# A change to a kernel

A Trainium2 kernel in raw Bass. Each change is traced through the code before it is run; then its result is given, and at the end why.

## The inputs

From the reference program:

~~~python
D_MODEL = 1024
BATCH = 1
SEQ = 128
DEPTH = 1
DEC_BATCH = 1
DEC_SEQ = 512
PAST_LEN = 128
GRID_W = 64
D_CONV = D_MODEL // 2
CONV_GROUPS = 8
CONV_WIDTH = 3
GLA_HEADS = 4
GLA_DV = (D_MODEL - D_CONV) // GLA_HEADS
GLA_DK = GLA_DV // 2
GLA_DK_TOT = GLA_HEADS * GLA_DK
GLA_DV_TOT = GLA_HEADS * GLA_DV
GLA_LOW_RANK = 16
GLA_TAU = 16.0
GLA_CHUNK = 64
N_EXPERTS = 16
EC_CAPACITY_FACTOR = 2
D_EXPERT = 1024
N_MOD = 6
EPS = 1e-6
SPLIT_SIZES = (D_CONV, D_CONV, D_CONV, GLA_DK_TOT, GLA_DK_TOT, GLA_DV_TOT, GLA_DV_TOT, 2 * GLA_LOW_RANK)
P_TOT = 3 * D_CONV + 2 * GLA_DK_TOT + 2 * GLA_DV_TOT + 2 * GLA_LOW_RANK
kernel_name = "hybrid_conv_gla_ec_moe_diffusion_step"
_drawn_inputs = setup_inputs
def setup_inputs(seed: int = 0) -> dict:
    key = jax.random.key(seed)
    ks = jax.random.split(key, 24)
    nrm = lambda k, shape, s: jax.random.normal(k, shape, jnp.float32) * s
    D = D_MODEL
    return {
        "x_prompt": nrm(ks[0], (BATCH, SEQ, D), 1.0),
        "x_sample": nrm(ks[1], (DEC_BATCH, DEC_SEQ, D), 1.0),
        "state_gla_fwd": nrm(ks[2], (DEC_BATCH, DEPTH, GLA_HEADS, GLA_DK, GLA_DV), 0.5),
        "state_gla_bwd": nrm(ks[3], (DEC_BATCH, DEPTH, GLA_HEADS, GLA_DK, GLA_DV), 0.5),
        "c": nrm(ks[4], (DEC_BATCH, D), 1.0),
        "c_ctx": nrm(ks[5], (D,), 1.0),
        "w_mod": nrm(ks[6], (DEPTH, D, N_MOD * D), 0.5 * D ** -0.5),
        "b_mod": nrm(ks[7], (DEPTH, N_MOD * D), 0.02),
        "g_norm1": 1.0 + nrm(ks[8], (DEPTH, D), 0.02),
        "g_norm2": 1.0 + nrm(ks[9], (DEPTH, D), 0.02),
        "w_in": nrm(ks[10], (DEPTH, D, P_TOT), D ** -0.5),
        "w_conv": nrm(ks[11], (DEPTH, CONV_WIDTH, D_CONV), CONV_WIDTH ** -0.5),
        "b_conv": nrm(ks[12], (DEPTH, D_CONV), 0.02),
        "w_a_up_f": nrm(ks[13], (DEPTH, GLA_LOW_RANK, GLA_DK_TOT), GLA_LOW_RANK ** -0.5),
        "b_a_f": 1.0 + nrm(ks[14], (DEPTH, GLA_DK_TOT), 0.5),
        "w_a_up_b": nrm(ks[15], (DEPTH, GLA_LOW_RANK, GLA_DK_TOT), GLA_LOW_RANK ** -0.5),
        "b_a_b": 1.0 + nrm(ks[16], (DEPTH, GLA_DK_TOT), 0.5),
        "g_gla_norm": 1.0 + nrm(ks[17], (DEPTH, GLA_HEADS, GLA_DV), 0.02),
        "w_out": nrm(ks[18], (DEPTH, D, D), D ** -0.5),
        "w_router": nrm(ks[19], (DEPTH, D, N_EXPERTS), D ** -0.5),
        "w_gate": nrm(ks[20], (DEPTH, N_EXPERTS, D, D_EXPERT), D ** -0.5),
        "w_up": nrm(ks[21], (DEPTH, N_EXPERTS, D, D_EXPERT), D ** -0.5),
        "w_down": nrm(ks[22], (DEPTH, N_EXPERTS, D_EXPERT, D), D_EXPERT ** -0.5),
        "g_final": 1.0 + nrm(ks[23], (D,), 0.02),
    }
def setup_inputs(seed=0):
    import zlib
    import numpy as np
    out = dict(_drawn_inputs(seed))
    spreads = {}
    factors = {'state_gla_fwd': 8.0,
     'state_gla_bwd': 8.0,
     'g_norm2': 7.779,
     'b_conv': 8.0,
     'g_gla_norm': 8.0,
     'g_final': 2.898}
    for name, (base, spread) in spreads.items():
        noise = np.random.default_rng([zlib.crc32(name.encode()), seed]).standard_normal(out[name].shape)
        drawn = base * np.exp(spread * noise) if base else spread * noise
        out[name] = __import__('jax').numpy.asarray(drawn.astype(out[name].dtype))
    for name, factor in factors.items():
        out[name] = (out[name] * factor).astype(out[name].dtype)
    return out
~~~

## The kernel

This version passes the check below. Parts that the changes do not touch are left out, as marked.

~~~python
from contextlib import ExitStack
import concourse.bass as bass
from concourse import mybir
F32 = mybir.dt.float32
F32R = mybir.dt.float32r
U32 = mybir.dt.uint32
I32 = mybir.dt.int32
ALU = mybir.AluOpType
ACT = mybir.ActivationFunctionType
AX = mybir.AxisListType
P = 128
D = 1024
KC = D // P
T_LAT, T_CTX = 512, 128
T = T_LAT + T_CTX
NT = T // P
# ... lines 17 to 19 left out
H, DK, DV = 4, 64, 128
C = 64
NCH, NCH_LAT = T // C, T_LAT // C
LR = 16
TAU = 16.0
E = 16
CAP_L, CAP_C = 2 * T_LAT // E, 2 * T_CTX // E
SLOTS = CAP_L + CAP_C
NMOD = 6
EPS = 1e-6
P_TOT = 3 * 512 + 2 * H * DK + 2 * H * DV + 2 * LR
R_BMOD, R_G1, R_G2, R_C, R_CONV, R_BCONV, R_GLA, R_BA = 0, 48, 56, 64, 80, 92, 96, 100
R_ALL = 104
# ... lines 33 to 45 left out
R_KD = R_QD + 10240
R_KST = R_KD + 10240
# ... lines 48 to 54 stand in the diff
W_XR = W_HI + 16384
B_XS = A_P2
B_XT = B_XS + 8192
# ... lines 58 to 68 left out
B_GFC = B_GFL + 2048
B_ADD = B_GFC + 1024
# ... lines 71 to 79 stand in the diff
    jobs += ["xb0", "xb1", "mod7", "xb2", "modT7", "xb3"]
    jobs += ["og0", "og1", "mod8", "og2", "modT8", "og3"]
    jobs += [f"kv{n}" for n in KV_ORDER]
    jobs += ["g1_0", "g1_1", "att0", "att1", "mod9", "modT9"]
    jobs += ["o0", "att2", "o1", "att3", "oT0", "o2", "att4", "oT1", "o3", "oT2", "o4", "oT3", "oT4"]
    jobs += ["wo0", "wo1", "x2T0", "wo2", "lg0", "x2T1", "mod10", "wo3", "lg1", "modT10", "x2T2", "wo4", "x2T3", "lg2",
             "mod11", "x2T4", "lg3", "lg4", "modT11", "pT", "g2_0", "g2_1", "ixT", "pcT"]
# ... lines 87 to 95 stand in the diff
CHUNK_JOBS = {"qk": ("q0", "q1", "k0", "k1"), "v": ("v4",) * 4,
              **{name: tuple(f"{name}{j}" for j in range(4)) for name in ("xc", "xv", "xb", "og")}}
def unit_place(name):
    n = UNITS.index(name)
    return PLACES[n], PLACES[:n].count(PLACES[n])
def last_job(unit):
    return CHUNK_JOBS[unit][3] if unit in CHUNK_JOBS else "wo4" if unit[:2] == "wo" else unit
def job(name):
    return JOBS.index(name)
def build(nc, x_prompt, x_sample, s_fwd, s_bwd, c, c_ctx, w_mod, b_mod, g_norm1, g_norm2, w_in, w_conv, b_conv,
# ... lines 106 to 108 left out
    with ctx:
        def at(name, offset, shape, dt=F32):
            return nc.alloc_sbuf_tensor_at(name, shape, dt, offset=offset)
        def sem(name):
            return ctx.enter_context(nc.semaphore(name))
# ... lines 114 to 123 left out
        ident = small("ident", [P, P])
        param = small("param", [P, R_ALL])
        mod = small("mod", [P, NMOD * KC, 2])
        scale1 = small("scale1", [P, KC, 2])
        scale2 = small("scale2", [P, KC, 2])
# ... lines 129 to 138 left out
        last = small("last", [P, 6, 2])
        logits = small("logits", [P, NT, E])
        w_router_sb = small("w_router_sb", [P, KC, E])
# ... lines 142 to 150 left out
        kd = at("kd", R_KD, [P, H, T])
        ksT = at("ksT", R_KST, [P, NT, H, P])
        v_sb = at("v_sb", R_V, [P, NT, H * DV])
        att_sb = [at("att_sb0", R_HLO + 16384, [P, 2, H, P]), at("att_sb1", R_ALOW, [P, 2, H, P])]
        w_hi = at("w_hi", W_HI, [P, KC, 512], F32R)
# ... lines 156 to 161 stand in the diff
        yT_lo = at("yT_lo", W_YT, [P, KC, T], F32R)
        yT_hi = at("yT_hi", R_V, [P, 2, KC, P], F32R)
# ... lines 164 to 174 left out
        mod_rows = at("mod_rows", A_G2B + 2048, [P, 2, 512])
# ... lines 176 to 183 left out
        xT = at("xT", B_XT, [P, 2, KC, 96])
# ... lines 185 to 207 left out
        hn = nc.dram_tensor("hn", [T, D], F32, kind="Internal").ap()
        sum_l = nc.dram_tensor("sum_l", [T_LAT, D], F32, kind="Internal").ap()
        sum_c = nc.dram_tensor("sum_c", [T_CTX + PAD, D], F32, kind="Internal").ap()
        xs_square = at("xs_square", RING + (6 * (E - 1) + 6) % RING_SLOTS * SLOT, [P, 2, D])
        pairs = [ctx.enter_context(nc.psum_tensor(f"pair{i}", [P, 2 * 512], F32)) for i in range(4)]
        names = """job_done prm_in tail_in st_in const_ready mask_ready param_ready silu_ready o_sum o_mean o_root
            silu_zero decay_zero modrow_ready mod_sum mod_ready scale_ready ss_ready mean_ready root_ready
            xr_ready hT_low hT_high raw_even raw_odd hT_hi_ready hT_ready whi_ready wlo_ready yThi_ready yTlo_ready alow_ready qk_first qk_second abs_ready min_ready softplus_ready cum_ready
            exp_b_ready exp_mb_ready dec_ready diff_ready exp_d_ready ks_ready ksT_ready v_sb_ready xc_ready
            u_ready conv_mid conv_ready ya_ready og_act og_ready kv_ready state_step att_ready o_sq o_norm
            yb_ready g1_ready g2_ready wo_half wo_read x2_ready h2_low h2_high lg_ready exp_ready
            smax_ready probs_ready probsT_ready selr_ready idx_ready state_out fin_state dve_chain act_chain
            pool_chain gu_used dl_done d_used xTp_done xT_lat xT_ctx xT_zero gul_done silu_lat silu_ctx act_l_ready
            act_c_ready aTp_l aTp_c aT_ready aTc_ready yl_ready yc_ready yl_added yc_added sums_in
            left_in last_ready last_sq last_sum last_mean last_root last_out tables_ready pad_ready
            fss_ready fmean_ready froot_ready gfin_in fin_ready fin_out""".split()
        (job_done, prm_in, tail_in, st_in, const_ready, mask_ready, param_ready, silu_ready, o_sum, o_mean, o_root,
         silu_zero, decay_zero, modrow_ready, mod_sum, mod_ready, scale_ready, ss_ready, mean_ready, root_ready,
         xr_ready, hT_low, hT_high, raw_even, raw_odd, hT_hi_ready, hT_ready, whi_ready, wlo_ready, yThi_ready, yTlo_ready, alow_ready, qk_first, qk_second, abs_ready, min_ready, softplus_ready, cum_ready,
         exp_b_ready, exp_mb_ready, dec_ready, diff_ready, exp_d_ready, ks_ready, ksT_ready, v_sb_ready, xc_ready,
         u_ready, conv_mid, conv_ready, ya_ready, og_act, og_ready, kv_ready, state_step, att_ready, o_sq,
# ... lines 229 to 232 left out
         left_in, last_ready, last_sq, last_sum, last_mean, last_root, last_out, tables_ready, pad_ready,
# ... lines 234 to 247 stand in the diff
            read_by[f"att{t}"] = [(att_ready, 2 * (t + 1))]
            read_by[f"o{t}"] = [(o_sq, t + 1), (o_norm, t + 1)]
            read_by[f"oT{t}"] = [(yb_ready, t + 1)]
            read_by[f"wo{t}"] = [(wo_read, 2 * t + 2)]
            read_by[f"x2T{t}"] = [(h2_low, t + 1), (h2_high, t + 1)]
            read_by[f"lg{t}"] = [(lg_ready, t + 1)]
        for i, n in enumerate(("q0", "q1", "k0", "k1")):
            read_by[n] = [(qk_first, i + 1), (qk_second, i + 1)]
# ... lines 256 to 263 left out
        for i, n in enumerate(KV_ORDER):
            read_by[f"kv{n}"] = [(kv_ready, i + 1)]
        for v in range(2):
            read_by[f"g1_{v}"] = [(g1_ready, v + 1)]
            read_by[f"g2_{v}"] = [(g2_ready, v + 1)]
        def vec(t):
            return 0 if t < NT - 1 else 1
        def rounded(unit):
            return wo_hi[int(unit[2])] if unit[:2] == "wo" else w_hi
# ... lines 273 to 286 stand in the diff
            return ap.rearrange("p (s n) -> p s n", s=2)
        gate_ps, up_ps = pairs[0][:, 0:512], pairs[0][:, 512:1024]
        ctx_ps, sc_ps = pairs[1][:, 0:512], pairs[1][:, 512:1024]
        y_ps = [pairs[3][:, 0:512], pairs[3][:, 512:1024]]
        rows_l, rows_c = (r.rearrange("t (b n) -> (t b) n", b=b) for r, b in ((sum_l, 2), (sum_c, 4)))
        def xT_ps(kk):
            o = kk // 4 * 512 + kk % 4 * SLOTS
            return pairs[2][:, o:o + SLOTS]
        block = ctx.enter_context(nc.Block())
        @block.sync
        def _(sp):
            def load_unit(n):
                name = UNITS[n]
                place, turns = unit_place(name)
                if turns:
                    last = max(i for i in range(n) if PLACES[i] == place)
                    sp.wait_ge(job_done, job(last_job(UNITS[last])) + 1)
                if name.startswith("mod"):
                    src = w_mod[0, :, 512 * int(name[3:]):512 * (int(name[3:]) + 1)]
                elif name.startswith("wo"):
                    src = w_out[0, :, 512 * int(name[2:]):512 * (int(name[2:]) + 1)]
                else:
                    src = w_in[0, :, IN_COLS[name]:IN_COLS[name] + 512]
                sp.dma_start(p1w[place][:, :, :], src.rearrange("(k p) n -> p k n", p=P)).then_inc(p1_full[place], 16)
            sp.dma_start(param_rows[R_C:R_C + KC, :], c[0].rearrange("(r p) -> r p", p=P)).then_inc(prm_in, 16)
            sp.dma_start(param_rows[R_C + KC:R_C + 2 * KC, :], c_ctx.rearrange("(r p) -> r p", p=P)).then_inc(prm_in, 16)
# ... lines 313 to 327 stand in the diff
                             ).then_inc(tail_in, 16)
# ... lines 329 to 335 stand in the diff
            sp.dma_start(states[DK:P, NCH_LAT - 1, :, :], s_bwd[0, 0].rearrange("h d v -> d h v")).then_inc(st_in, 16)
            for n in range(UNITS.index("wo0"), len(UNITS) - 2):
                load_unit(n)
            sp.wait_ge(fin_state, 1)
            sp.dma_start(new_f[0, 0].rearrange("h d v -> d h v"), final_state[0:DK, :, :]).then_inc(state_out, 16)
            sp.dma_start(new_b[0, 0].rearrange("h d v -> d h v"), final_state[DK:P, :, :]).then_inc(state_out, 16)
            def load_expert(e, k):
                for u in range(6):
                    half = u // 2 if u < 4 else u - 4
                    w = (w_gate, w_up)[u % 2] if u < 4 else w_down
                    n = 6 * k + u
                    if n >= RING_SLOTS:
                        if u < 2:
                            sp.wait_ge(d_used, 2 * e - 3 + u)
                        else:
                            sp.wait_ge(gu_used, 2 * e - 1 + (u - 2) // 2)
                    elif n == 0:
                        sp.wait_ge(yb_ready, NT)
                        load_unit(len(UNITS) - 2)
                        load_unit(len(UNITS) - 1)
                        sp.wait_ge(job_done, job("mod10") + 1)
                    elif n == 1:
                        sp.wait_ge(job_done, job("wo4") + 1)
                    elif n == P1_SLOTS[3]:
                        sp.wait_ge(job_done, job("mod11") + 1)
                    elif n == 4:
                        sp.wait_ge(job_done, job("lg3") + 1)
                    elif n == 6:
                        sp.wait_ge(xs_full[0], 16)
                    elif n == 7:
                        sp.wait_ge(state_out, 32)
                        sp.wait_ge(idx_ready, 2)
                    rows = slice(half * 512, (half + 1) * 512)
# ... lines 369 to 373 left out
            sp.dma_start(gfin[:, :], g_final.partition_broadcast(P)).then_inc(gfin_in, 16)
            load_expert(E - 1, E - 1)
            sp.wait_ge(yl_added, 16 * (E - 1))
            sp.wait_ge(yc_added, 16 * (E - 1))
            for t in range(NT):
                sp.dma_start(x_sb[:, t, :], sum_l[tile(t), :] if t < NT - 1 else sum_c[0:P, :]).then_inc(sums_back[t], 16)
            for t in range(NT):
                sp.wait_ge(fin_ready, t + 1)
                dst = y_sample[0, tile(t), :] if t < NT - 1 else y_prompt[0]
                sp.dma_start(dst, x_sb[:, t, :]).then_inc(fin_out, 16)
            sp.wait_ge(fin_out, 16 * NT)
            sp.wait_ge(last_out, 32)
        @block.gpsimd
        def _(pool):
# ... lines 388 to 397 left out
            g.affine_select(out=ident[:, :], in_=ident[:, :], compare_op=ALU.not_equal, fill=1.0, base=0,
                            pattern=[[-1, P]], channel_multiplier=1).then_inc(const_ready, 1)
            g.memset(w_decay[:, :, :], 0.0).then_inc(decay_zero, 1)
            link(g.memset(scan_mask[:, :], 1.0))
            g.memset(scan_mask[0:DK, 0:T:C], 0.0).then_inc(mask_ready, 1)
            g.memset(scan_mask[DK:P, C - 1:T:C], 0.0).then_inc(mask_ready, 1)
            pool.wait_ge(mask_ready, 2)
# ... lines 405 to 407 left out
            g.memset(keep_f[0:C, C:P], 0.0).then_inc(mask_ready, 1)
            pool.wait_ge(mask_ready, 3)
# ... lines 410 to 412 left out
            g.memset(keep_b[C:P, 0:C], 0.0).then_inc(mask_ready, 1)
            pool.wait_ge(mask_ready, 4)
            pool.wait_ge(job_done, job("og3") + 1)
            for b in range(2):
                g.memset(att_sb[b][:, :, :, :], 0.0).then_inc(mask_ready, 1)
            pool.wait_ge(mask_ready, 6)
            pool.wait_ge(job_done, job("wo4") + 1)
# ... lines 420 to 465 left out
        def _(act):
# ... lines 467 to 478 left out
            ):
                act.dma_start(param_rows[r0:r0 + src.shape[0], :], src).then_inc(prm_in, 16)
            act.wait_ge(param_ready, 1)
            act.wait_ge(silu_zero, 1)
            a.activation(silu_c[:, :, 0:2].rearrange("p k v -> p v k"),
                         param[:, R_C:R_C + 2 * KC].rearrange("p (v k) -> p v k", v=2), ACT.Silu
# ... lines 485 to 497 stand in the diff
                    act.wait_ge(ss_ready, t - 1)
# ... lines 499 to 522 stand in the diff
                                       scale=scale1[:, k, v:v + 1])
                ins.then_inc(raw_odd, 1)
# ... lines 525 to 538 stand in the diff
                    ins = a.activation(split(dst[d * DK:(d + 1) * DK, 2 * int(name[1]), :]), halves(pp[0:DK, :]), ACT.Copy)
                ins.then_inc(qk_first, 1)
            def decay(h):
# ... lines 542 to 544 left out
                a.activation(split(work_b[:, :]), halves(pp), ACT.Abs, bias=param[:, R_BA + h:R_BA + h + 1]
# ... lines 546 to 560 left out
            def values(t):
                pp = result(act, f"v{t}")
                a.activation(v_sb[:, t, :], pp[:, 0:512], ACT.Copy).then_inc(v_sb_ready, 1)
            def conv_input(j):
                pp = result(act, f"xc{j}")
                a.activation(split(u_sb[:, j, :]), halves(pp), ACT.Copy).then_inc(xc_ready, 1)
# ... lines 567 to 594 left out
            def centre_tap(j):
                act.wait_ge(u_ready, j + 1)
                a.activation(yT[:, j, :], u_sb[:, j, :], ACT.Identity,
                             scale=param[:, R_CONV + CH + j:R_CONV + CH + j + 1],
                             bias=param[:, R_BCONV + j:R_BCONV + j + 1]).then_inc(conv_mid, 1)
# ... lines 600 to 619 left out
            def gate_row(name, v, dst, ready):
                pp = result(act, name)
                a.activation(dst[:, v, :], pp[:, :], ACT.Copy).then_inc(ready, 1)
# ... lines 623 to 637 left out
            def o_square(t):
                pp = result(act, f"o{t}")
                if t:
                    act.wait_ge(o_sum, t)
                a.activation(norm_sq[:, :], pp[:, 0:512], ACT.Square).then_inc(o_sq, 1)
                act.wait_ge(o_mean, t + 1)
                a.activation(hrms[:, 2, :], hrms[:, 1, :], ACT.Sqrt).then_inc(o_root, 1)
            def mixed_hi(t):
                act.wait_ge(yb_ready, t + 1)
                act.wait_ge(ya_ready, CH)
                act.wait_ge(job_done, job("o4" if t < 2 else f"wo{t - 2}") + 1)
                a.activation(yT_hi[:, t % 2, :, :], yT[:, :, tile(t)], ACT.Copy).then_inc(yThi_ready, 1)
# ... lines 650 to 666 left out
            def h2_turn(t):
                pp = result(act, f"x2T{t}")
                if t >= 2:
                    act.wait_ge(job_done, job(f"lg{t - 2}") + 1)
                for k in range(KC // 2):
                    ins = a.activation(h2T[t % 2][:, k, :], pp[:, k * P:(k + 1) * P], ACT.Identity,
# ... lines 673 to 679 stand in the diff
                if t + 2 < NT:
# ... lines 681 to 683 left out
                if t == 2:
                    mod_row(10)
# ... lines 686 to 721 left out
            a.activation(left_c[:, :], y_c[:, (E - 1) % 2, :], ACT.Square, accum_out=last[:, 0, 1:2]).then_inc(last_sq, 1)
            act.wait_ge(last_mean, 1)
            a.activation(last[:, 2, :], last[:, 1, :], ACT.Sqrt).then_inc(last_root, 1)
        @block.vector
        def _(dve):
# ... lines 727 to 733 left out
            v.tensor_copy(param[:, :], pp[:, 0:R_ALL]).then_inc(param_ready, 1)
# ... lines 735 to 745 left out
            def modulation(u):
                pp = result(dve, f"modT{u}")
# ... lines 748 to 761 stand in the diff
            dve.wait_ge(root_ready, 1)
# ... lines 763 to 776 stand in the diff
                splits[0] += 1
                place = unit_place(name)[0]
# ... lines 779 to 785 stand in the diff
            def modulated(k):
                for i, cols in enumerate((slice(0, T_LAT), slice(T_LAT, T))):
                    ins = v.tensor_scalar(hT[:, k, cols], hT[:, k, cols], scale1[:, k, i:i + 1], mod[:, k, i:i + 1],
                                          ALU.mult, ALU.add)
                ins.then_inc(raw_even, 1)
            def tokens_lo(k):
                dve.wait_ge(hT_hi_ready, k + 1)
# ... lines 793 to 807 stand in the diff
                    ins = v.tensor_copy(split(dst[d * DK:(d + 1) * DK, 2 * int(name[1]) + 1, :]), halves(pp[DK:P, :]))
                ins.then_inc(qk_second, 1)
            def decay(h):
                pp = result(dve, f"la{h}")
                dve.wait_ge(abs_ready, h + 1)
                v.tensor_scalar(split(work_a[:, :]), halves(pp), param[:, R_BA + h:R_BA + h + 1], 0.0,
# ... lines 814 to 833 left out
                if h >= 2:
                    dve.wait_ge(job_done, job(f"ks{h - 2}") + 1)
                dve.wait_ge(exp_d_ready, h + 1)
                v.tensor_tensor(ks_row[:, h % 2, :], kd[:, h, :], work_a[:, :], ALU.mult)
                dve.wait_ge(exp_mb_ready, h + 1)
                v.tensor_tensor(kd[:, h, :], kd[:, h, :], work_d[:, :], ALU.mult).then_inc(ks_ready, 1)
            q_k("q0", qd)
# ... lines 841 to 850 stand in the diff
            decay(0)
            decay(1)
            for j in range(3):
                split_lo("xc", j)
            modulation(4)
            split_lo("xc", 3)
            decay(2)
            split_lo("xv", 0)
# ... lines 859 to 911 left out
            dve.wait_ge(job_done, job("og3") + 1)
            v.memset(states[0:DK, NCH_LAT, :, :], 0.0).then_inc(state_step, 1)
            v.memset(states[DK:P, NCH - 1, :, :], 0.0).then_inc(state_step, 1)
            def state(n, d):
                rows = slice(0, DK) if d == 0 else slice(DK, P)
                m = n + 1 if d == 0 else n - 1
                last = (n == NCH - 1 and d == 0) or (n == NCH_LAT and d == 1)
                dst = final_state[rows] if last else states[rows, m]
# ... lines 920 to 924 left out
            dve.wait_ge(st_in, 32)
            dve.wait_ge(dec_ready, H)
            for i in range(NCH_LAT - 1):
                for d in range(2):
                    n = i if d == 0 else NCH_LAT - 1 - i
                    dve.wait_ge(kv_ready, KV_ORDER.index(n) + 1)
# ... lines 931 to 933 left out
            def att_mask(t):
                pp = result(dve, f"att{t}")
                if t >= 2:
                    dve.wait_ge(job_done, job(f"o{t - 2}") + 1)
# ... lines 938 to 942 left out
            dve.wait_ge(mask_ready, 6)
# ... lines 944 to 950 left out
            dve.wait_ge(state_step, STEPS + 2)
# ... lines 952 to 958 stand in the diff
                v.tensor_reduce(hrms[:, 0, :], heads(norm_sq[:, :]), AX.X, ALU.add).then_inc(o_sum, 1)
                dve.wait_ge(o_sum, t + 1)
                v.tensor_scalar(hrms[:, 1, :], hrms[:, 0, :], 1.0 / DV, EPS, ALU.mult, ALU.add).then_inc(o_mean, 1)
                dve.wait_ge(o_root, t + 1)
                inverse_root(hrms, slice(0, H))
                pp = result(dve, f"o{t}")
                if t:
                    dve.wait_ge(job_done, job(f"oT{t - 1}") + 1)
                v.tensor_tensor(heads(norm_r[:, :]), heads(pp[:, 0:512]),
                                hrms[:, 5, :].unsqueeze(2).to_broadcast([P, H, DV]), ALU.mult).then_inc(o_norm, 1)
# ... lines 969 to 991 left out
            def high_chunks(t):
                pp = result(dve, f"x2T{t}")
                if t >= 2:
                    dve.wait_ge(job_done, job(f"lg{t - 2}") + 1)
                for k in range(KC // 2, KC):
                    ins = v.tensor_scalar(h2T[t % 2][:, k, :], pp[:, k * P:(k + 1) * P],
                                          scale2[:, k, vec(t):vec(t) + 1], mod[:, 3 * KC + k, vec(t):vec(t) + 1],
                                          ALU.mult, ALU.add)
                ins.then_inc(h2_high, 1)
# ... lines 1001 to 1012 stand in the diff
                    v.tensor_tensor(xr[:, t % 2, cols], pp[:, cols], gate1b[:, vec(t), cols], ALU.mult
                                    ).then_inc(wo_read, 1)
                    dve.wait_ge(wo_read, 2 * t + half + 1)
# ... lines 1016 to 1034 left out
            dve.wait_ge(job_done, job("wo4") + 1)
# ... lines 1036 to 1069 left out
            v.tensor_copy(four(selr[:, 3, :])[:, :, 0:CAP_C],
                          topv_c[:, 0:CAP_C].unsqueeze(1).to_broadcast([E, 4, CAP_C])).then_inc(selr_ready, 1)
# ... lines 1072 to 1075 left out
            def tokens(e, k):
# ... lines 1077 to 1079 left out
                dst = xT[:, k % 2, :, CAP_L:SLOTS].rearrange("p (b k) s -> p b k s", b=2)
                by = lambda ap: ap.rearrange("p (b k) v -> p b k v", b=2).to_broadcast([P, 2, 4, CAP_C])
                v.tensor_tensor(dst, src, by(scale2[:, :, 1:2]), ALU.mult).then_inc(xT_ctx, 1)
                dve.wait_ge(xT_ctx, 2 * e + 1)
                v.tensor_tensor(dst, dst, by(mod[:, 3 * KC:4 * KC, 1:2]), ALU.add).then_inc(xT_ctx, 1)
# ... lines 1085 to 1125 left out
            v.memset(xT[:, :, :, SLOTS:96], 0.0).then_inc(xT_zero, 1)
# ... lines 1127 to 1146 left out
            v.tensor_scalar(last[:, 1, :], sc_ps[:, 0:4:3], 1.0 / D, EPS, ALU.mult, ALU.add).then_inc(last_mean, 1)
# ... lines 1148 to 1155 left out
        def _(pe):
            mm, turn = nc.tensor.matmul, nc.tensor.transpose
            def unit_wait(name):
                place, turns = unit_place(name)
                pe.wait_ge(p1_full[place], 16 * (turns + 1))
                return p1w[place]
            done = [0]
            def end(ins, name):
                assert JOBS[done[0]] == name, (JOBS[done[0]], name)
                done[0] += 1
                ins.then_inc(job_done, 1)
            def turn_params():
                pe.wait_ge(prm_in, 160)
                pe.wait_ge(const_ready, 1)
                pp = claim(pe, "prm")
                end(turn(pp[:, 0:R_ALL], param_rows[:, :], ident[0:R_ALL, 0:R_ALL]), "prm")
            def mod_products(u):
                w = unit_wait(f"mod{u}")
                pe.wait_ge(silu_ready, 1)
                pp = claim(pe, f"mod{u}")
                for k in range(KC):
                    g = 32 * (k % 4)
# ... lines 1178 to 1187 stand in the diff
                pp = claim(pe, name)
                for k in range(KC):
                    ins = turn(pp[:, tile(k)], rows[:, tile(k)], ident[:, :])
                end(ins, name)
            def passes(w_hi_part, w_lo_part, tokens_hi_part, tokens_lo_part):
# ... lines 1193 to 1209 stand in the diff
                for s in range(2):
                    tok = slice(s * HALF, (s + 1) * HALF)
                    for k in range(KC):
                        g = 32 * (k % 4)
                        for i, h in enumerate((hT_hi, hT_lo)):
                            ins = mm(pp[g:g + 32, s * 512:s * 512 + HALF], w_tail[:, k, :],
                                     h[:, k, tok].bitcast(F32), start=k < 4 and i == 0, stop=k >= 4 and i == 1)
                end(ins, "alow")
            def log_decay(h):
                pe.wait_ge(alow_ready, 1)
                pe.wait_ge(tail_in, 144)
                pp = claim(pe, f"la{h}")
                for s in range(2):
                    ins = mm(pp[:, s * 512:s * 512 + HALF], w_decay[:, h, :], a_lowT[:, s * HALF:(s + 1) * HALF],
                             start=True, stop=True)
                end(ins, f"la{h}")
            def values(t):
                lo = w_lo[unit_place("v")[0]]
                pp = claim(pe, f"v{t}")
                for s in range(2):
                    pe.wait_ge(wlo_ready, SPLITS.index(("v", 2 * s + 1)) + 1)
# ... lines 1231 to 1235 left out
                end(ins, f"v{t}")
            def turn_ks(h):
                pe.wait_ge(ks_ready, h + 1)
                pp = claim(pe, f"ks{h}")
                for t in range(NT):
# ... lines 1241 to 1260 stand in the diff
            values(0)
            values(1)
            values(2)
            mod_products(4)
# ... lines 1265 to 1341 left out
            turn_heads(3)
# ... lines 1343 to 1349 stand in the diff
                        ins = mm(pp[:, half * 512:(half + 1) * 512], y, w, start=k == 0 and i == 0,
                                 stop=k == KC - 1 and i == 2)
                if half == 1:
                    end(ins, f"wo{t}")
# ... lines 1354 to 1481 left out
            mm(sc_ps[:, 2:4], add_c[:, :], last[:, 0, :], start=True, stop=True).then_inc(last_sum, 1)
# ... lines 1483 to 1486 left out
def kernel(**inputs):
# ... lines 1488 to 1492 left out
    for name in _INS:
        a = np.ascontiguousarray(inputs[name])
        arrays[f"in_{name}"] = a
        args.append(nc.dram_tensor(f"in_{name}", a.shape, mybir.dt.from_np(a.dtype), kind="ExternalInput").ap())
    for i, shape in enumerate(_OUTS):
        args.append(nc.dram_tensor(f"out_{i}", shape, F32, kind="ExternalOutput").ap())
# ... lines 1499 to 1501 left out
~~~

## The check

Each version is built for the chip and then run in the instruction-level simulator with its race detector on. The run must end, and the outputs must be finite and agree with the reference within bounds. A version can fail by a data race, a semaphore race, a deadlock, NaN or inf, wrong values, a read of memory that it has not written, or a refusal by the build. The simulator fills memory that was never written with NaN and refuses most reads of bytes that still belong to an earlier tile. The race detector takes semaphore waits and drains, with what follows from them, as order. Queue order serves between TensorE's matmuls and transposes, except in the row-tile case below; on another engine it does not order a compute instruction's write after an earlier compute instruction's read, whatever the distance. It also counts as data races, when nothing orders them, two engines on one PSUM bank and 32-partition quadrant, reads included; two matmuls from different row tiles of one tiling mode into one bank and quadrant; and two Pool instructions in which different Q7 cores both read or both write the same 16 partitions, the cores being counted from each operand's start partition. A wait on an engine's compute instruction covers its earlier compute instructions. Most reads of SBUF or PSUM bytes last written under another tensor's name are refused, padding included.

## Change 1, to the kernel above

~~~diff
--- before.py
+++ after.py
@@ -48,7 +48,7 @@
 R_V = RING + 7 * SLOT
 R_FIN = R_V + 10240
 R_ALOW = R_FIN + 2048
-P1_SLOTS = (5, 6, 0, 3)
+P1_SLOTS = (5, 6, 0, 3, 7)
 W_YT = A_P2
 W_KS = W_YT + 10240
 W_HI = W_YT + 20480
@@ -71,9 +71,8 @@
 assert B_ADD + 1024 <= RING and W_XR + 8192 <= RING
 PAD = 32
 def first_phase_jobs():
-    jobs = ["prm", "mod0", "mod1", "modT0"] + [f"xT{t}" for t in range(NT)]
-    jobs += ["mod2", "modT1", "modT2", "mod3", "modT3"]
-    jobs += ["q0", "q1", "alow", "k0", "k1", "la0", "la1"]
+    jobs = ["prm"] + [f"xT{t}" for t in range(NT)] + ["mod0", "modT0", "mod2", "modT2"]
+    jobs += ["mod1", "modT1", "mod3", "modT3", "q0", "q1", "k0", "alow", "k1", "la0", "la1"]
     jobs += ["v0", "v1", "v2", "mod4", "v3", "v4", "ks0", "ks1", "modT4", "la2"]
     jobs += ["xc0", "xc1", "mod5", "xc2", "modT5", "xc3", "ks2"]
     jobs += ["xv0", "la3", "xv1", "mod6", "xv2", "modT6", "xv3", "ks3"]
@@ -87,9 +86,21 @@
     return jobs
 KV_ORDER = [0, 7, 1, 6, 2, 5, 3, 4, 8, 9]
 JOBS = first_phase_jobs()
-UNITS = ["mod0", "mod1", "mod2", "mod3", "qk", "v", "mod4", "xc", "mod5", "xv", "mod6", "xb", "mod7", "og", "mod8", "wo0",
+OPENED = ["q0", "q1", "k0"]
+CLAIMS = [n for n in JOBS[:JOBS.index("mod1")]] + OPENED + [n for n in JOBS[JOBS.index("mod1"):] if n not in OPENED]
+PAIR, BEFORE = {}, {}
+def place_jobs():
+    last = {}
+    for name in CLAIMS:
+        n = CLAIMS.index(name)
+        pair = CLAIMS.index("mod1") % 4 if name in ("modT1", "mod3", "modT3") else (n - 3 if n > CLAIMS.index("modT3") else n) % 4
+        PAIR[name], BEFORE[name] = pair, last.get(pair)
+        last[pair] = name
+place_jobs()
+MOD_ORDER = [0, 2, 1, 3, 4, 5, 6, 7, 8, 9, 10, 11]
+UNITS = ["mod0", "mod2", "qk", "mod1", "mod3", "v", "mod4", "xc", "mod5", "xv", "mod6", "xb", "mod7", "og", "mod8", "wo0",
          "mod9", "wo1", "mod10", "mod11"]
-PLACES = [0, 1, 0, 1, 0, 1, 0, 0, 1, 1, 0, 0, 1, 1, 0, 0, 1, 1, 2, 3]
+PLACES = [2, 5, 0, 1, 4, 1, 0, 0, 1, 1, 0, 0, 1, 1, 0, 0, 1, 1, 2, 3]
 IN_COLS = {"xb": 0, "xc": 512, "xv": 1024, "qk": 1536, "v": 2048, "og": 2560}
 CHUNK_UNITS = ["qk", "v", "xc", "xv", "xb", "og"]
 SPLITS = [(name, j) for name in CHUNK_UNITS + ["wo0", "wo1"] for j in range(4)]
@@ -156,6 +167,7 @@
         wo_hi = [at("wo_hi0", R_HLO, [P, KC, 512], F32R), at("wo_hi1", W_HI, [P, KC, 512], F32R)]
         final_state = at("final_state", R_FIN, [P, H, DV])
         p1w = [at(f"p1w{i}", RING + slot * SLOT, [P, KC, 512]) for i, slot in enumerate(P1_SLOTS)]
+        p1w.append(at("p1w5", W_HI, [P, KC, 512]))
         w_lo = [at(f"w_lo{i}", RING + P1_SLOTS[i] * SLOT, [P, KC, 512], F32R) for i in range(2)]
         xn = at("xn", R_QD, [P, NT, D])
         yT = at("yT", W_YT, [P, KC, T])
@@ -234,14 +246,14 @@
          fss_ready, fmean_ready, froot_ready, gfin_in, fin_ready, fin_out) = [sem(n) for n in names]
         x_in = [sem(f"x_in{t}") for t in range(NT)]
         sums_back = [sem(f"sums_back{t}") for t in range(NT)]
-        p1_full = [sem(f"p1_full{i}") for i in range(4)]
+        p1_full = [sem(f"p1_full{i}") for i in range(6)]
         w_full = [sem(f"w_full{i}") for i in range(RING_SLOTS)]
         xs_full = [sem(f"xs_full{i}") for i in range(2)]
         hn_out = [sem(f"hn_out{i}") for i in range(2)]
         read_by = {"prm": [(param_ready, 1)], "alow": [(alow_ready, 1)], "pT": [(probsT_ready, 1)]}
-        for u in range(12):
-            read_by[f"mod{u}"] = [(modrow_ready, u + 1)]
-            read_by[f"modT{u}"] = [(mod_sum, u + 1)]
+        for i, u in enumerate(MOD_ORDER):
+            read_by[f"mod{u}"] = [(modrow_ready, i + 1)]
+            read_by[f"modT{u}"] = [(mod_sum, i + 1)]
         for t in range(NT):
             read_by[f"xT{t}"] = [(hT_low, t + 1), (hT_high, t + 1)]
             read_by[f"v{t}"] = [(v_sb_ready, t + 1)]
@@ -273,14 +285,13 @@
         def tile(t):
             return slice(t * P, (t + 1) * P)
         def claim(pe, name):
-            n = job(name)
-            if n >= 4:
-                for signal, value in read_by[JOBS[n - 4]]:
+            if BEFORE[name]:
+                for signal, value in read_by[BEFORE[name]]:
                     pe.wait_ge(signal, value)
-            return pairs[n % 4]
+            return pairs[PAIR[name]]
         def result(eng, name):
             eng.wait_ge(job_done, job(name) + 1)
-            return pairs[job(name) % 4]
+            return pairs[PAIR[name]]
         def halves(ap):
             return ap.rearrange("p (s n) -> p s n", s=2)[:, :, 0:HALF]
         def split(ap):
@@ -313,15 +324,13 @@
             sp.dma_start(param_rows[R_GLA:R_GLA + H, :], g_gla_norm[0]).then_inc(prm_in, 16)
             sp.dma_start(param_rows[R_BA:R_BA + H, 0:DK], b_a_f[0].rearrange("(h d) -> h d", d=DK)).then_inc(prm_in, 16)
             sp.dma_start(param_rows[R_BA:R_BA + H, DK:P], b_a_b[0].rearrange("(h d) -> h d", d=DK)).then_inc(prm_in, 16)
-            load_unit(0)
             for t in range(NT):
                 src = x_sample[0, tile(t), :] if t < NT - 1 else x_prompt[0]
                 sp.dma_start(x_sb[:, t, :], src).then_inc(x_in[t], 16)
-            for n in range(1, 4):
+            for n in range(UNITS.index("v")):
                 load_unit(n)
             sp.dma_start(w_tail[:, :, :], w_in[0, :, P_TOT - 2 * LR:].rearrange("(k p) n -> p k n", p=P)
                          ).then_inc(tail_in, 16)
-            load_unit(4)
             sp.wait_ge(decay_zero, 1)
             for r in range(0, P, 2 * LR):
                 sp.dma_start(w_decay[r:r + LR, :, 0:DK], w_a_up_f[0].rearrange("r (h d) -> r h d", d=DK)
@@ -329,7 +338,7 @@
                 sp.dma_start(w_decay[r + LR:r + 2 * LR, :, DK:P], w_a_up_b[0].rearrange("r (h d) -> r h d", d=DK)
                              ).then_inc(tail_in, 16)
             sp.dma_start(w_router_sb[:, :, :], w_router[0].rearrange("(k p) n -> p k n", p=P)).then_inc(tail_in, 16)
-            for n in range(5, UNITS.index("wo0")):
+            for n in range(UNITS.index("v"), UNITS.index("wo0")):
                 load_unit(n)
             sp.wait_ge(job_done, job("og3") + 1)
             sp.dma_start(states[0:DK, 0, :, :], s_fwd[0, 0].rearrange("h d v -> d h v")).then_inc(st_in, 16)
@@ -485,13 +494,13 @@
                          ).then_inc(silu_ready, 1)
             def mod_row(u):
                 pp = result(act, f"mod{u}")
-                if u >= 2:
-                    act.wait_ge(job_done, job(f"modT{u - 2}") + 1)
-                a.activation(mod_rows[:, u % 2, :], pp[:, 0:512], ACT.Copy).then_inc(modrow_ready, 1)
+                i = MOD_ORDER.index(u)
+                if i >= 2:
+                    act.wait_ge(job_done, job(f"modT{MOD_ORDER[i - 2]}") + 1)
+                a.activation(mod_rows[:, i % 2, :], pp[:, 0:512], ACT.Copy).then_inc(modrow_ready, 1)
             def square_sum(t):
                 a.activation(xr[:, t % 2, :], x_sb[:, t, :], ACT.Square, accum_out=rms[:, 0, t:t + 1]
                              ).then_inc(ss_ready, 1)
-            mod_row(0)
             for t in range(NT):
                 act.wait_ge(x_in[t], 16)
                 if t >= 2:
@@ -499,24 +508,22 @@
                 square_sum(t)
             act.wait_ge(mean_ready, 1)
             a.activation(rms[:, 2, :], rms[:, 1, :], ACT.Sqrt).then_inc(root_ready, 1)
-            mod_row(1)
             for t in range(NT):
                 pp = result(act, f"xT{t}")
                 a.activation(hT[:, 0:KC // 2, tile(t)], pp[:, 0:512].rearrange("p (k n) -> p k n", n=P), ACT.Copy
                              ).then_inc(hT_low, 1)
+            mod_row(0)
             mod_row(2)
-            mod_row(3)
             def split_hi(name, j):
                 place, turns = unit_place(name)
                 act.wait_ge(p1_full[place], 16 * (turns + 1))
                 if name[:2] == "wo":
                     act.wait_ge(job_done, job("og3") + 1)
-                elif name != "qk":
+                elif name == "qk":
+                    act.wait_ge(job_done, job("mod2") + 1)
+                else:
                     act.wait_ge(job_done, job(CHUNK_JOBS[CHUNK_UNITS[CHUNK_UNITS.index(name) - 1]][j]) + 1)
                 a.activation(rounded(name)[:, :, tile(j)], p1w[place][:, :, tile(j)], ACT.Copy).then_inc(whi_ready, 1)
-            act.wait_ge(scale_ready, 1)
-            act.wait_ge(hT_low, NT)
-            act.wait_ge(hT_high, NT)
             def modulated(k):
                 for v, cols in enumerate((slice(0, T_LAT), slice(T_LAT, T))):
                     ins = a.activation(hT[:, k, cols], hT[:, k, cols], ACT.Identity, bias=mod[:, k, v:v + 1],
@@ -525,14 +532,21 @@
             def tokens_hi(k):
                 act.wait_ge(raw_odd if k % 2 else raw_even, k // 2 + 1)
                 a.activation(hT_hi[:, k, :], hT[:, k, :], ACT.Copy).then_inc(hT_hi_ready, 1)
+            split_hi("qk", 0)
+            act.wait_ge(hT_low, NT)
+            act.wait_ge(hT_high, NT)
             for k in range(0, KC, 2):
+                act.wait_ge(scale_ready, 1 + k // 4)
                 modulated(k + 1)
                 tokens_hi(k)
                 tokens_hi(k + 1)
                 if k == 0:
-                    split_hi("qk", 0)
-            for j in range(1, 4):
-                split_hi("qk", j)
+                    split_hi("qk", 1)
+                    split_hi("qk", 2)
+                elif k == 2:
+                    mod_row(1)
+                    split_hi("qk", 3)
+                    mod_row(3)
             def q_k(name, dst):
                 pp = result(act, name)
                 for d in range(2):
@@ -673,7 +687,7 @@
                                        bias=mod[:, 3 * KC + k, vec(t):vec(t) + 1],
                                        scale=scale2[:, k, vec(t):vec(t) + 1])
                 ins.then_inc(h2_low, 1)
-            act.wait_ge(scale_ready, 2)
+            act.wait_ge(scale_ready, 3)
             for t in range(NT - 1):
                 if t >= 1:
                     h2_turn(t - 1)
@@ -748,14 +762,14 @@
                 src = pp[:, 0:512].rearrange("p (j g r) -> p j r g", j=4, g=4)[:, :, 0:2, :]
                 cols = slice(4 * u, 4 * u + 4)
                 v.tensor_reduce(mod[:, cols, :], src, AX.X, ALU.add).then_inc(mod_sum, 1)
-                dve.wait_ge(mod_sum, u + 1)
+                dve.wait_ge(mod_sum, MOD_ORDER.index(u) + 1)
                 v.tensor_tensor(mod[:, cols, :], mod[:, cols, :],
                                 param[:, R_BMOD + 4 * u:R_BMOD + 4 * u + 4].unsqueeze(2).to_broadcast([P, 4, 2]),
                                 ALU.add).then_inc(mod_ready, 1)
-            def scales(dst, chunk, g_row, u):
+            def scales(dst, chunk, g_row, u, lo, hi):
                 dve.wait_ge(mod_ready, u)
-                v.scalar_tensor_tensor(out=dst[:, :, :], in0=mod[:, chunk:chunk + KC, :], scalar=1.0,
-                                       in1=param[:, g_row:g_row + KC].unsqueeze(2).to_broadcast([P, KC, 2]),
+                v.scalar_tensor_tensor(out=dst[:, lo:hi, :], in0=mod[:, chunk + lo:chunk + hi, :], scalar=1.0,
+                                       in1=param[:, g_row + lo:g_row + hi].unsqueeze(2).to_broadcast([P, hi - lo, 2]),
                                        op0=ALU.add, op1=ALU.mult).then_inc(scale_ready, 1)
             dve.wait_ge(ss_ready, NT)
             mean_square(slice(0, NT), mean_ready)
@@ -763,14 +777,13 @@
             inverse_root(rms, slice(0, NT))
             for t in range(NT):
                 v.tensor_scalar(xn[:, t, :], x_sb[:, t, :], rms[:, 5, t:t + 1], None, ALU.mult).then_inc(xr_ready, 1)
-            dve.wait_ge(param_ready, 1)
-            modulation(0)
             for t in range(NT):
                 pp = result(dve, f"xT{t}")
                 v.tensor_copy(hT[:, KC // 2:KC, tile(t)], pp[:, 512:1024].rearrange("p (k n) -> p k n", n=P)
                               ).then_inc(hT_high, 1)
-            for u in range(1, 4):
-                modulation(u)
+            dve.wait_ge(param_ready, 1)
+            modulation(0)
+            modulation(2)
             splits = [0]
             def split_lo(name, j):
                 assert SPLITS[splits[0]] == (name, j)
@@ -779,7 +792,7 @@
                 dve.wait_ge(whi_ready, splits[0])
                 v.tensor_tensor(w_lo[place][:, :, tile(j)], p1w[place][:, :, tile(j)],
                                 rounded(name)[:, :, tile(j)].bitcast(F32), ALU.subtract).then_inc(wlo_ready, 1)
-            scales(scale1, KC, R_G1, 4)
+            scales(scale1, KC, R_G1, 2, 0, KC // 2)
             dve.wait_ge(scale_ready, 1)
             dve.wait_ge(hT_low, NT)
             dve.wait_ge(hT_high, NT)
@@ -793,15 +806,23 @@
                 v.tensor_tensor(hT_lo[:, k, :], hT[:, k, :], hT_hi[:, k, :].bitcast(F32), ALU.subtract
                                 ).then_inc(hT_ready, 1)
             modulated(0)
-            for k in range(0, KC, 2):
-                if k + 2 < KC:
-                    modulated(k + 2)
+            split_lo("qk", 0)
+            modulated(2)
+            tokens_lo(0)
+            tokens_lo(1)
+            split_lo("qk", 1)
+            split_lo("qk", 2)
+            tokens_lo(2)
+            tokens_lo(3)
+            modulation(1)
+            split_lo("qk", 3)
+            modulation(3)
+            scales(scale1, KC, R_G1, 4, KC // 2, KC)
+            dve.wait_ge(scale_ready, 2)
+            modulated(4)
+            modulated(6)
+            for k in range(4, KC):
                 tokens_lo(k)
-                tokens_lo(k + 1)
-                if k == 0:
-                    split_lo("qk", 0)
-            for j in range(1, 4):
-                split_lo("qk", j)
             def q_k(name, dst):
                 pp = result(dve, name)
                 for d in range(2):
@@ -841,10 +862,10 @@
             split_lo("v", 0)
             q_k("q1", qd)
             split_lo("v", 1)
+            q_k("k0", kd)
+            split_lo("v", 2)
             pp = result(dve, "alow")
             v.tensor_copy(split(a_lowT[:, :]), halves(pp)).then_inc(alow_ready, 1)
-            q_k("k0", kd)
-            split_lo("v", 2)
             q_k("k1", kd)
             split_lo("v", 3)
             dve.wait_ge(mask_ready, 4)
@@ -952,7 +973,7 @@
             state(NCH - 1, 0)
             state(NCH_LAT, 1).then_inc(fin_state, 1)
             modulation(9)
-            scales(scale2, 4 * KC, R_G2, 10)
+            scales(scale2, 4 * KC, R_G2, 10, 0, KC)
             heads = lambda ap: ap.rearrange("p (h n) -> p h n", h=H)
             def head_norm(t):
                 dve.wait_ge(o_sq, t + 1)
@@ -1001,12 +1022,12 @@
             def router_row(t):
                 pp = result(dve, f"lg{t}")
                 v.tensor_copy(logits[:, t, :], pp[:, 0:E]).then_inc(lg_ready, 1)
-            dve.wait_ge(scale_ready, 2)
+            dve.wait_ge(scale_ready, 3)
             for t in range(NT):
                 if t >= 2:
                     dve.wait_ge(hn_out[t % 2], 16 * (t // 2))
                     dve.wait_ge(job_done, job(f"x2T{t - 2}") + 1)
-                pp = pairs[job(f"wo{t}") % 4]
+                pp = pairs[PAIR[f"wo{t}"]]
                 for half in range(2):
                     cols = slice(512 * half, 512 * half + 512)
                     dve.wait_ge(*((wo_half, t + 1) if half == 0 else (job_done, job(f"wo{t}") + 1)))
@@ -1178,10 +1199,11 @@
                     ins = mm(pp[g:g + 32, 0:512], silu_c[:, k, :], w[:, k, :], start=k < 4, stop=k >= 4)
                 end(ins, f"mod{u}")
             def mod_turn(u):
-                pe.wait_ge(modrow_ready, u + 1)
+                i = MOD_ORDER.index(u)
+                pe.wait_ge(modrow_ready, i + 1)
                 pp = claim(pe, f"modT{u}")
                 for j in range(4):
-                    ins = turn(pp[:, tile(j)], mod_rows[:, u % 2, tile(j)], ident[:, :])
+                    ins = turn(pp[:, tile(j)], mod_rows[:, i % 2, tile(j)], ident[:, :])
                 end(ins, f"modT{u}")
             def turn_rows(name, ready, rows):
                 pe.wait_ge(xr_ready, ready)
@@ -1193,17 +1215,17 @@
                 return ((w_hi_part, tokens_hi_part), (w_hi_part, tokens_lo_part), (w_lo_part, tokens_hi_part))
             def project(name, unit, j):
                 pe.wait_ge(wlo_ready, SPLITS.index((unit, j)) + 1)
+                pp = claim(pe, name)
+                end(project_rows(pp, unit, j, range(KC)), name)
+            def project_rows(pp, unit, j, rows):
                 lo = w_lo[unit_place(unit)[0]]
-                pp = claim(pe, name)
-                for k in range(KC):
-                    if name == "q0":
-                        pe.wait_ge(hT_ready, k + 1)
+                for k in rows:
                     for i, (w, h) in enumerate(passes(w_hi[:, k, tile(j)], lo[:, k, tile(j)], hT_hi[:, k, :],
                                                       hT_lo[:, k, :])):
                         for s in range(2):
                             ins = mm(pp[:, s * 512:s * 512 + HALF], w, h[:, s * HALF:(s + 1) * HALF],
                                      start=k == 0 and i == 0, stop=k == KC - 1 and i == 2)
-                end(ins, name)
+                return ins
             def low_rank():
                 pe.wait_ge(tail_in, 16)
                 pp = claim(pe, "alow")
@@ -1241,20 +1263,37 @@
                     ins = turn(pp[:, tile(t)], ks_row[:, h % 2, tile(t)], ident[:, :])
                 end(ins, f"ks{h}")
             turn_params()
-            mod_products(0)
-            mod_products(1)
-            mod_turn(0)
             for t in range(NT):
                 turn_rows(f"xT{t}", t + 1, xn[:, t])
+            mod_products(0)
+            mod_turn(0)
             mod_products(2)
+            mod_turn(2)
+            opened = []
+            for j, name in enumerate(OPENED):
+                opened.append(claim(pe, name))
+                pe.wait_ge(wlo_ready, SPLITS.index(("qk", j)) + 1)
+                for k in range(2):
+                    pe.wait_ge(hT_ready, k + 1)
+                    project_rows(opened[j], "qk", j, (k,))
+            mod_products(1)
+            pe.wait_ge(hT_ready, 3)
+            for j in range(3):
+                project_rows(opened[j], "qk", j, (2,))
             mod_turn(1)
-            mod_turn(2)
             mod_products(3)
+            pe.wait_ge(hT_ready, 4)
+            project_rows(opened[0], "qk", 0, (3,))
             mod_turn(3)
-            project("q0", "qk", 0)
-            project("q1", "qk", 1)
+            for j in range(1, 3):
+                project_rows(opened[j], "qk", j, (3,))
+            for k in range(4, KC):
+                pe.wait_ge(hT_ready, k + 1)
+                for j, name in enumerate(OPENED):
+                    ins = project_rows(opened[j], "qk", j, (k,))
+                    if k == KC - 1:
+                        end(ins, name)
             low_rank()
-            project("k0", "qk", 2)
             project("k1", "qk", 3)
             log_decay(0)
             log_decay(1)
@@ -1343,7 +1382,7 @@
             def output_projection(t, half):
                 pe.wait_ge(yTlo_ready, t + 1)
                 pe.wait_ge(wlo_ready, SPLITS.index((f"wo{half}", 3)) + 1)
-                pp = claim(pe, f"wo{t}") if half == 0 else pairs[job(f"wo{t}") % 4]
+                pp = claim(pe, f"wo{t}") if half == 0 else pairs[PAIR[f"wo{t}"]]
                 for k in range(KC):
                     for i, (w, y) in enumerate(passes(wo_hi[half][:, k, :], w_lo[half][:, k, :],
                                                       yT_hi[:, t % 2, k, :], yT_lo[:, k, tile(t)])):
~~~

### Trace

1. The hunks in order.
   - `P1_SLOTS` gains slot 7.
   - The job list moves the `xT` jobs first and uses mod order 0, 2, 1, 3, with `alow` after `k0`.
   - `CLAIMS`, `PAIR` and `BEFORE` replace `job % 4` for PSUM pairs.
   - `UNITS` and `PLACES` are reordered, and `p1w5` is placed at `W_HI`.
   - `p1_full` grows to six semaphores.
   - `read_by`, `claim` and `result` use the new tables.
   - The SP loads come in a new order.
   - On ACT, `mod_row` uses `MOD_ORDER`, with new places for the qk splits and the scale waits. `scale_ready` 2 becomes 3.
   - On DVE, modulation goes 0, 2, then 1, 3, and `scales` is done in halves.
   - The `alow` copy moves behind `k0`.
   - On PE, `q0`, `q1` and `k0` are open together, with `mod1` and `mod3` in between.

2. Which pairs result? CLAIMS runs prm 0, xT0..xT4 1-5, mod0 6, modT0 7, mod2 8, modT2 9, q0 10, q1 11, k0 12, mod1 13, modT1 14, mod3 15, modT3 16, alow 17, k1 18.
   - `13 % 4` is 1, so mod1, modT1, mod3 and modT3 all use pair 1.
   - q0, q1 and k0 use pairs 2, 3 and 0.
   - alow is (17-3)%4 = 2, k1 is 3, la0 is 0, la1 is 1.
   - The predecessors are q0 after mod0, q1 after modT0, k0 after mod2, mod1 after modT2, alow after q0, k1 after q1, la0 after k0 and la1 after modT3. Each pair has one open user.

3. Does an open group lose its written-bits? The Trainium skill's PSUM page says `first_mm` clears a whole bank over the quadrants written. While q0, q1 and k0 are open in pairs 2, 3 and 0, the only other writes go to pair 1. `start=k == 0 and i == 0` fires once per bank, at row 0, and later rows add. The groups stay intact.

4. Does `end` agree with JOBS? PE issues prm, xT0-4, mod0, modT0, mod2, modT2, then the opened rows with no `end`, then mod1, modT1, mod3, modT3. At `k == KC - 1` it ends q0, q1, k0, followed by alow and k1. That is the JOBS order, so the assertion holds and `job_done` values keep their meaning.

5. Semaphore counts for the mods: `modrow_ready` rises 1, 2, 3, 4 for units 0, 2, 1, 3, as ACT issues `mod_row(0)`, `(2)`, `(1)`, `(3)`. `read_by` uses the same index. Buffer `i % 2` for i=2 waits for modT0, and for i=3 waits for modT2, the right earlier occupants. `mod_sum` in `modulation` waits on `MOD_ORDER.index(u) + 1`. Units 4 to 11 keep their positions, so these counts agree.

6. Are the half scales fed? Unit u fills `4 * u` to `4 * u + 4`. mod0 gives shift 0-3, mod2 gives columns 8-11, mod1 gives shift 4-7, mod3 gives 12-15. `scales(scale1, KC, R_G1, 2, 0, KC // 2)` reads columns 8-11 after `mod_ready` 2. The second half reads 12-15 after 4. ACT waits `1 + k // 4`: 1 at k=0 and k=2, 2 at k=4 and k=6, and its odd chunks 1, 3, 5, 7 lie in the matching halves. DVE waits 1 before `modulated(0)` and 2 before `modulated(4)`. `scale2` is the third increment, and both printed later waits read 3.

7. Could the interleaving deadlock?
   - ACT runs split qk0, `modulated(1)`, `tokens_hi(0)`, `tokens_hi(1)`, splits 1 and 2, `modulated(3)`, `tokens_hi(2)`, `tokens_hi(3)`, mod_row 1, split 3, mod_row 3.
   - DVE runs `modulated(0)`, lo 0 (whi 1), `modulated(2)`, tokens_lo 0 and 1, lo 1 and 2, tokens_lo 2 and 3, modulation 1, lo 3, modulation 3.
   - PE needs `wlo_ready` 1, 2, 3 and `hT_ready` 2 before mod1. All come before DVE's modulation 1.
   - modT1 needs modrow 3. ACT copies it once mod1 is done, needing nothing later from DVE.
   - mod3 waits `mod_sum` 3, then modT3 waits modrow 4, behind only split 3.
   - The last trip has `raw_even` 4 from `modulated(6)`, then `hT_hi_ready` 7 and 8, then `hT_ready` 8. No cycle appears.

8. After the opened rows, DVE runs q0, lo v0, q1, lo v1, k0, lo v2, alow, k1. lo v2 needs the v2 split, which waits for k0; k0 ended before low_rank. `alow` claims after q0's readers and does not need DVE's later work. `log_decay(0)` waits for `alow_ready`, which follows. ACT's matching order is left out, but no printed dependency runs backwards.

9. Places and loads. mod0 is place 2 (slot 0), mod2 place 5, qk place 0, mod1 place 1, mod3 place 4, v place 1. The first five have `turns` 0. v waits for mod1 and fills `p1_full[1]` to 32. mod10 is the second turn of place 2: PE expects 32, and SP waits for mod0. mod4 follows qk and waits for k1.

10. Does `p1w5` clash with `w_hi`? mod2 is read by PE from W_HI. ACT's `elif name == "qk":` waits for `job("mod2") + 1` before each split, so the write follows the read. Every later `w_hi` read has been written under that name.

11. Slot 7 is `R_V = RING + 7 * SLOT`, 16384 bytes: 10240 of `v_sb`, 2048 of `final_state`, and the first 4096 of `R_ALOW`. `v_sb` is written after v0 is done and `att_sb1` after og3, both behind mod3. `a_lowT` is written after alow, also behind mod3. Its placement, and that of `w_tail` or `w_decay` should either lie there, is on lines left out.

12. Slot 0: who else holds it early? Its load for mod10 waits for `yb_ready` NT, so it belongs to phase-one data whose place is left out. If it holds `hT_hi`, the first write waits on `raw_even`, hence `scale_ready`, hence modT2, after mod0's matmuls. Printed lines show no earlier writer there.

13. Experts use pairs by fixed index. JOBS has 111 entries, so the tail shifts from n%4 to (n-3)%4: g2_0, g2_1, ixT, pcT move to pairs 0, 1, 2, 3. ixT before `xT_ps` is covered if the gather follows `idx_ready`. pcT now lies in the y pair, which is used later than xT. The expert waits are left out, and the printed lines give no conflict.

14. Removed waits: `scale_ready` 1, `hT_low` and `hT_high` on ACT return before `modulated(1)`. DVE's `param_ready` returns before `modulation(0)`; the xT copies between read no `param`. `wo` halves use `PAIR`, matching `claim`.

15. Forecast: no printed line fails. The riskiest new access is the early use of slots 0 and 7 and of W_HI. W_HI is closed by the mod2 wait, and slot 7's printed tenants are closed by later job waits. The residue is the unseen layout and the shifted tail pairs. A pass is the likelier result.

Verdict before the run: it passes the check (chance of passing: 77 in 100).

### Result

The version failed with a semaphore race.

~~~text
SemaphoreRace: PE (I-2819) waits for semaphore $102 tail_in >= 16, which can be met by SP (I-168) (incremented it to 16) and also by SP (I-178) (incremented it to 160): on hardware the wait may pass after either.
~~~

## Trying a fix

The message names PE's wait in `low_rank`, `pe.wait_ge(tail_in, 16)`. Ten SP loads raise `tail_in` by 16 each: `w_tail` to 16 (I-168), eight `w_decay` loads to 144, and `w_router_sb` to 160 (I-178). The wait means `w_tail`, but the router's increment is ordered neither after that wait nor after `w_tail`'s increment, so its sixteen could satisfy it while `w_tail` is unfinished. The change removed `load_unit(4)`, which waited for a PE job between `w_tail` and the others; that likely hid the weak count. Separate waits or loads would serialise SP; a new semaphore would shift counts that left-out lines may use. Counting all ten loads needs neither. `log_decay` has the same slip: 144 leaves one load uncounted. Both waits become 160.

~~~diff
--- before.py
+++ after.py
@@ -1228,5 +1228,5 @@
                 return ins
             def low_rank():
-                pe.wait_ge(tail_in, 16)
+                pe.wait_ge(tail_in, 160)
                 pp = claim(pe, "alow")
                 for s in range(2):
@@ -1240,5 +1240,5 @@
             def log_decay(h):
                 pe.wait_ge(alow_ready, 1)
-                pe.wait_ge(tail_in, 144)
+                pe.wait_ge(tail_in, 160)
                 pp = claim(pe, f"la{h}")
                 for s in range(2):
~~~

At 160 every printed increment is counted, so no other load can satisfy either wait. Deadlock is unlikely: units before `v` have no earlier turn in their places, and the small loads wait only for `decay_zero`, which needs nothing from `low_rank` on a printed line. The larger risk is a second fault hidden behind this one, in the left-out layout around slots 0 and 7 or in the shifted tail pairs. A pass is somewhat more likely than not. Chance of passing: 62 in 100.

The patched version passed the check.

The pass confirms that the shared count was the fault, though not the 160 in `log_decay` alone, nor a chip, which was not run. The patch cures it with more order than needed: `low_rank` reads `w_tail`, yet now waits for nine further loads. The 160 in `log_decay` adds no order, because PE has already waited for 160 in `low_rank`. "The same slip" overstates: `alow_ready` likely covered the 144. Left-out users of `tail_in` were a guess.

## Why change 1 failed

An increment that a wait did not count is safe if it is ordered after the wait, or after the increments that the wait counted. It can race only when it is ordered after neither. For two DMAs of one queue, queue order alone gives neither.

Before the change, what likely protected `low_rank` was the landing of the qk load, rather than `load_unit(4)`'s wait for a PE job. That load was issued after `w_tail`, and PE had finished `q0`, whose splits need it. The Trainium skill's DMA page says that each engine's increment lands after that engine's earlier writes. Both transfers span 128 partitions, hence likely 16 engines, so a full qk count covered `w_tail`.

The change issues every unit before "v", qk included, ahead of `w_tail`. On the printed lines, no load that PE awaits before `low_rank` then follows it.

The same page warns that DMAs in flight sharing a semaphore can fill each other's count, so a chip could read a `w_tail` that has not landed (not run). Such a count would mix several loads, from engines that run ahead of one still busy with `w_tail`. The try's "its sixteen could satisfy it" is too simple: the router's load also spans 128 partitions, so each of its own sixteen would likely follow that engine's `w_tail` writes.

The trace in hindsight. No step visited `tail_in`. Step 1 reduced the hunk to "The SP loads come in a new order", and step 9 checked only the places, turns and `p1_full` counts. Step 8 passed `low_rank` without looking at its unchanged wait. The removed `load_unit(4)` just below `.then_inc(tail_in, 16)`, with nine further increments against a wait of 16, showed the fault. Step 15's "no printed line fails" was therefore false.

The 144 in `log_decay` also went unchecked. It likely held through `alow_ready`: DVE makes the `alow` copy after `split_lo("v", 2)`, which needs the v load issued after the router.

To carry over. When a change reorders DMA issues, list every increment of each semaphore among them; for a wait below the total, check that each increment it does not count is ordered after the wait or after those it counts. Where neither holds, look for what else proved to the reader that the intended transfer had landed, such as a later transfer already awaited, and see whether it still does.
